# A change to a kernel

A Trainium2 kernel in Tile for eight cores. Each change is traced through the code before it is run; then its result is given, and at the end why.

## The reference

~~~python
import math
import jax, jax.numpy as jnp
from jax import lax
import numpy as np
D_MODEL = 2048
BATCH = 1
SEQ = 256
DEPTH = 2
HEAD_DIM = 128
N_ATTN_HEADS = D_MODEL // (2 * HEAD_DIM)
N_CONV_GROUPS = D_MODEL // (2 * HEAD_DIM)
D_ATTN = N_ATTN_HEADS * HEAD_DIM
D_CONV = N_CONV_GROUPS * HEAD_DIM
D_MIX = D_ATTN + D_CONV
D_IN = 3 * D_ATTN + 3 * D_CONV
SPLIT_POINTS = (D_ATTN, 2 * D_ATTN, 3 * D_ATTN, 3 * D_ATTN + D_CONV, 3 * D_ATTN + 2 * D_CONV)
D_FF = 4 * D_MODEL
CONV_WIDTH = 3
DILATED_CONFIGS = ((128, 1), (512, 4), (2048, 16))
BAND_BLOCK = 128
ROPE_THETA = 10000.0
DEEPNORM_ALPHA = (2 * DEPTH) ** 0.25
DEEPNORM_BETA = (8 * DEPTH) ** -0.25
MOD_SCALE = 0.1
LN_EPS = 1e-5
RMS_EPS = 1e-6
NEG_INF = -1e30
kernel_name = "hymba_dilated_attn_shortconv_deepnorm_adaln"
def _layer_norm(x, g, b):
    xf = x.astype(jnp.float32)
    mu = jnp.mean(xf, axis=-1, keepdims=True)
    var = jnp.mean(jnp.square(xf - mu), axis=-1, keepdims=True)
    y = (xf - mu) * lax.rsqrt(var + LN_EPS) * g.astype(jnp.float32) + b.astype(jnp.float32)
    return y.astype(x.dtype)
def _group_rms_norm(x, g):
    b, s, d = x.shape
    xf = x.astype(jnp.float32).reshape(b, s, d // HEAD_DIM, HEAD_DIM)
    xf = xf * lax.rsqrt(jnp.mean(jnp.square(xf), axis=-1, keepdims=True) + RMS_EPS)
    return (xf.reshape(b, s, d) * g.astype(jnp.float32)).astype(x.dtype)
def _rotary(t):
    s, dh = t.shape[2], t.shape[3]
    inv_freq = ROPE_THETA ** (-jnp.arange(0, dh, 2, dtype=jnp.float32) / dh)
    ang = jnp.arange(s, dtype=jnp.float32)[:, None] * inv_freq[None, :]
    cos = jnp.concatenate([jnp.cos(ang), jnp.cos(ang)], axis=-1)
    sin = jnp.concatenate([jnp.sin(ang), jnp.sin(ang)], axis=-1)
    tf = t.astype(jnp.float32)
    t1, t2 = jnp.split(tf, 2, axis=-1)
    rot = jnp.concatenate([-t2, t1], axis=-1)
    return (tf * cos + rot * sin).astype(t.dtype)
def _dilated_branch(q, k, v, window, dilation):
    b, h, s, dh = q.shape
    span = window // dilation
    seg = s // dilation
    nblk = -(-seg // BAND_BLOCK)
    pad = nblk * BAND_BLOCK - seg
    def to_blocks(t):
        t = t.reshape(b, h, seg, dilation, dh).transpose(0, 1, 3, 2, 4)
        t = jnp.pad(t, ((0, 0), (0, 0), (0, 0), (0, pad), (0, 0)))
        return t.reshape(b, h, dilation, nblk, BAND_BLOCK, dh)
    def with_prev(t):
        prev = jnp.pad(t[:, :, :, :-1], ((0, 0), (0, 0), (0, 0), (1, 0), (0, 0), (0, 0)))
        return jnp.concatenate([prev, t], axis=4)
    qb = to_blocks(q)
    kk = with_prev(to_blocks(k))
    vv = with_prev(to_blocks(v))
    scores = jnp.einsum('bhrnqd,bhrnkd->bhrnqk', qb, kk,
                        preferred_element_type=jnp.float32) * (dh ** -0.5)
    qi = jnp.arange(BAND_BLOCK)[:, None]
    kj = jnp.arange(2 * BAND_BLOCK)[None, :]
    dist = BAND_BLOCK + qi - kj
    band = (dist >= 0) & (dist <= span)
    has_prev = (jnp.arange(nblk)[:, None, None] > 0) | (kj[None] >= BAND_BLOCK)
    valid = band[None] & has_prev
    scores = jnp.where(valid, scores, NEG_INF)
    lse = jax.nn.logsumexp(scores, axis=-1)
    probs = jnp.exp(scores - lse[..., None])
    out = jnp.einsum('bhrnqk,bhrnkd->bhrnqd', probs, vv.astype(jnp.float32))
    out = out.reshape(b, h, dilation, nblk * BAND_BLOCK, dh)[:, :, :, :seg]
    out = out.transpose(0, 1, 3, 2, 4).reshape(b, h, s, dh)
    lse = lse.reshape(b, h, dilation, nblk * BAND_BLOCK)[..., :seg]
    lse = lse.transpose(0, 1, 3, 2).reshape(b, h, s)
    return out, lse
def _dilated_mixture(q, k, v):
    outs, lses = [], []
    for window, dilation in DILATED_CONFIGS:
        o, l = _dilated_branch(q, k, v, window, dilation)
        outs.append(o)
        lses.append(l)
    weights = jax.nn.softmax(jnp.stack(lses, axis=0), axis=0)
    return jnp.sum(weights[..., None] * jnp.stack(outs, axis=0), axis=0)
def _causal_short_conv(h, w):
    s = h.shape[1]
    hp = jnp.pad(h, ((0, 0), (CONV_WIDTH - 1, 0), (0, 0)))
    return sum(w[i] * hp[:, i:i + s] for i in range(CONV_WIDTH))
def setup_float32(seed: int = 0) -> dict:
    key = jax.random.key(0)
    ks = jax.random.split(key, 16)
    f32 = jnp.float32
    col_scale = jnp.ones((D_IN,), f32).at[2 * D_ATTN:3 * D_ATTN].set(DEEPNORM_BETA)
    return {
        "x": jax.random.normal(ks[0], (BATCH, SEQ, D_MODEL), f32),
        "c": jax.random.normal(ks[1], (BATCH, D_MODEL), f32),
        "w_in": jax.random.normal(ks[2], (DEPTH, D_MODEL, D_IN), f32) * (D_MODEL ** -0.5) * col_scale,
        "conv_w": jax.random.normal(ks[3], (DEPTH, CONV_WIDTH, D_CONV), f32) * (CONV_WIDTH ** -0.5),
        "mix_norm_g": 1.0 + 0.02 * jax.random.normal(ks[4], (DEPTH, D_MIX), f32),
        "w_out": jax.random.normal(ks[5], (DEPTH, D_MIX, D_MODEL), f32) * (D_MIX ** -0.5) * DEEPNORM_BETA,
        "w_mod": jax.random.normal(ks[6], (DEPTH, D_MODEL, 6 * D_MODEL), f32) * (D_MODEL ** -0.5) * MOD_SCALE,
        "b_mod": 0.01 * jax.random.normal(ks[7], (DEPTH, 6 * D_MODEL), f32),
        "ln1_g": 1.0 + 0.02 * jax.random.normal(ks[8], (DEPTH, D_MODEL), f32),
        "ln1_b": 0.01 * jax.random.normal(ks[9], (DEPTH, D_MODEL), f32),
        "w_ff1": jax.random.normal(ks[10], (DEPTH, D_MODEL, D_FF), f32) * (D_MODEL ** -0.5) * DEEPNORM_BETA,
        "w_ff2": jax.random.normal(ks[11], (DEPTH, D_FF, D_MODEL), f32) * (D_FF ** -0.5) * DEEPNORM_BETA,
        "ln2_g": 1.0 + 0.02 * jax.random.normal(ks[12], (DEPTH, D_MODEL), f32),
        "ln2_b": 0.01 * jax.random.normal(ks[13], (DEPTH, D_MODEL), f32),
    }
def reference_float32(x, c, w_in, conv_w, mix_norm_g, w_out, w_mod, b_mod,
              ln1_g, ln1_b, w_ff1, w_ff2, ln2_g, ln2_b):
    b, s, _ = x.shape
    cond = jax.nn.silu(c)
    def heads(t):
        return t.reshape(b, s, N_ATTN_HEADS, HEAD_DIM).transpose(0, 2, 1, 3)
    for l in range(DEPTH):
        mod = cond @ w_mod[l] + b_mod[l]
        sh1, sc1, g1, sh2, sc2, g2 = jnp.split(mod[:, None, :], 6, axis=-1)
        u = x * (1.0 + sc1) + sh1
        proj = u @ w_in[l]
        q, k, v, gate_b, gate_c, h_in = jnp.split(proj, SPLIT_POINTS, axis=-1)
        attn = _dilated_mixture(_rotary(heads(q)), _rotary(heads(k)), heads(v))
        attn = attn.transpose(0, 2, 1, 3).reshape(b, s, D_ATTN).astype(x.dtype)
        conv = gate_b * _causal_short_conv(gate_c * h_in, conv_w[l])
        mixed = _group_rms_norm(jnp.concatenate([attn, conv], axis=-1), mix_norm_g[l])
        x = _layer_norm(DEEPNORM_ALPHA * x + (1.0 + g1) * (mixed @ w_out[l]), ln1_g[l], ln1_b[l])
        u = x * (1.0 + sc2) + sh2
        ff = jnp.square(jax.nn.relu(u @ w_ff1[l])) @ w_ff2[l]
        x = _layer_norm(DEEPNORM_ALPHA * x + (1.0 + g2) * ff, ln2_g[l], ln2_b[l])
    return x
_drawn_inputs = setup_float32
def setup_float32(seed=0):
    import zlib
    import numpy as np
    out = dict(_drawn_inputs(seed))
    spreads = {}
    factors = {'mix_norm_g': 5.493, 'ln1_b': 3.199, 'ln2_b': 3.284}
    for name, (base, spread) in spreads.items():
        noise = np.random.default_rng([zlib.crc32(name.encode()), seed]).standard_normal(out[name].shape)
        drawn = base * np.exp(spread * noise) if base else spread * noise
        out[name] = __import__('jax').numpy.asarray(drawn.astype(out[name].dtype))
    for name, factor in factors.items():
        out[name] = (out[name] * factor).astype(out[name].dtype)
    return out
def setup_inputs():
    return {k: jnp.asarray(v).astype(jnp.bfloat16) for k, v in setup_float32(0).items()}
def reference(**inputs):
    out = reference_float32(**{k: v.astype(jnp.float32) for k, v in inputs.items()})
    return jax.tree.map(lambda v: v.astype(jnp.bfloat16), out)
~~~

## The kernel

This version passes the check below.

~~~python
import math
import numpy as np
import concourse.bass as bass
from concourse import mybir
BF = mybir.dt.bfloat16
F32 = mybir.dt.float32
ALU = mybir.AluOpType
ACTF = mybir.ActivationFunctionType
ALL8 = ("core_a", "core_b", "hbm")
GROUPS = [list(range(8))]
D = 2048
S = 256
T = 128
L = 2
HD = 128
ALPHA = float((2 * L) ** 0.25)
LN_EPS = 1e-5
RMS_EPS = 1e-6
SCALE = HD ** -0.5
NEG = -1e30
NSLOT = 12
def input_shard_spec():
    return {
        "x": (None, None, ALL8),
        "w_in": (None, None, "core_a"),
        "mix_norm_g": (None, ALL8),
        "w_out": (None, None, ALL8),
        "ln1_g": (None, ALL8),
        "ln1_b": (None, ALL8),
        "ln2_g": (None, ALL8),
        "ln2_b": (None, ALL8),
        "w_ff1": (None, None, ALL8),
        "w_ff2": (None, ALL8, None),
    }
def _tables():
    inv = (10000.0 ** (-np.arange(0, HD, 2, dtype=np.float32) / HD)).astype(np.float32)
    ang = np.arange(S, dtype=np.float32)[:, None] * inv[None, :]
    cos = np.concatenate([np.cos(ang), np.cos(ang)], -1).T
    sin = np.concatenate([np.sin(ang), np.sin(ang)], -1).T
    q = np.arange(S)[:, None]
    k = np.arange(S)[None, :]
    d = q - k
    m = ((d >= 0) & (d <= 128)).astype(np.int32)
    m = m + ((d >= 0) & (d % 4 == 0)) + ((d >= 0) & (d % 16 == 0))
    bm = np.where(m > 0, np.log(np.maximum(m, 1)) / SCALE, NEG)
    f = np.concatenate([cos, sin, bm[:128, :128], bm[128:, :]], axis=1)
    ident = np.eye(128)
    rot = np.zeros((128, 128))
    for j in range(64):
        rot[j + 64, j] = -1.0
        rot[j, j + 64] = 1.0
    bm_t = np.concatenate([ident, rot], axis=1)
    sel = np.zeros((8, 128, 4))
    for r in range(8):
        a = 1.0 if r < 4 else 0.0
        e = math.sqrt(HD * RMS_EPS)
        sel[r] = [a, 1 - a, a * e, (1 - a) * e]
    return f.astype(np.float32), bm_t.astype(np.float32), sel.astype(np.float32)
def kernel(tc, ins, outs):
    nc = tc.nc
    out = outs[0]
    pid = nc.partition_id()
    f_np, b_np, sel_np = _tables()
    f_dram = nc.inline_tensor(f_np, name="tab_f")
    import ml_dtypes
    b_dram = nc.inline_tensor(b_np.astype(ml_dtypes.bfloat16), name="tab_b")
    sel_dram = nc.inline_tensor(sel_np.reshape(8 * 128, 4), name="tab_sel")
    from contextlib import ExitStack
    ctx = ExitStack()
    with ctx:
        const = ctx.enter_context(tc.sbuf_pool(name="const", bufs=1))
        wp = ctx.enter_context(tc.sbuf_pool(name="wp", bufs=NSLOT))
        comm = ctx.enter_context(tc.sbuf_pool(name="comm", bufs=1))
        work = ctx.enter_context(tc.sbuf_pool(name="work", bufs=2))
        pacc = ctx.enter_context(tc.psum_pool(name="pacc", bufs=3))
        patt = ctx.enter_context(tc.psum_pool(name="patt", bufs=3))
        pst = ctx.enter_context(tc.psum_pool(name="pst", bufs=1))
        nc.scalar.preload_act_table_set("natural_log_exp_and_others")
        stage = const.tile([36, 256], BF, name="stage")
        nc.scalar.dma_start(out=stage[28:36, :], in_=ins["c"][0, :].rearrange("(k c) -> k c", k=8))
        tb = const.tile([128, 256], BF, name="tb")
        nc.scalar.dma_start(out=tb[:], in_=b_dram[:, :])
        ident = tb[:, 0:128]
        rotm = tb[:, 128:256]
        bview = ins["b_mod"][:, :].flatten().rearrange("(v r c) -> v r c", v=12, r=8)
        nc.scalar.dma_start(
            out=stage[0:12, :].unsqueeze(1), in_=bview[:, bass.ds(pid, 1), :]
        )
        for i, n in enumerate(("ln1_g", "ln1_b", "ln2_g", "ln2_b", "mix_norm_g")):
            nc.scalar.dma_start(out=stage[12 + 2 * i : 14 + 2 * i, :], in_=ins[n][:, :])
        cview = ins["conv_w"][:, :, :].rearrange("l w (j c) -> (l w) j c", j=4)
        nc.scalar.dma_start(
            out=stage[22:28, :].unsqueeze(1), in_=cview[:, bass.ds(pid % 4, 1), :]
        )
        xt = const.tile([128, 2, 256], BF, name="xt")
        nc.scalar.dma_start(out=xt[:], in_=ins["x"][0].rearrange("(h p) d -> p h d", p=128))
        selt = const.tile([128, 4], F32, name="selt")
        nc.scalar.dma_start(out=selt[:], in_=sel_dram[bass.ds(pid * 128, 128), :])
        tf = const.tile([128, 896], F32, name="tf")
        nc.scalar.dma_start(out=tf[:], in_=f_dram[:, :])
        cos = tf[:, 0:256]
        sin = tf[:, 256:512]
        bm = [tf[:, 512:640], tf[:, 640:896]]
        am, cm, esc, ebi = (selt[:, i : i + 1] for i in range(4))
        ones = const.tile([128, 128], BF, name="ones")
        nc.vector.memset(ones[:], 1.0)
        ones8 = const.tile([8, 128], F32, name="ones8")
        nc.vector.memset(ones8[:], 1.0)
        pt0 = pst.tile([128, 2, 36], BF, name="st")
        for t in range(2):
            nc.tensor.transpose(pt0[:, t, :], stage[:, t * 128 : (t + 1) * 128], ident[0:36, 0:36])
        prm = const.tile([128, 2, 36], F32, name="prm")
        nc.vector.tensor_copy(prm[:], pt0[:])
        ex = const.tile([128, 2, 8], F32, name="ex")
        nc.scalar.activation(ex[:], prm[:, :, 28:36], ACTF.Exp, scale=-1.0)
        nc.vector.tensor_scalar(ex[:], ex[:], 1.0, None, op0=ALU.add)
        nc.vector.reciprocal(ex[:], ex[:])
        cond = const.tile([128, 8, 2], BF, name="cond")
        nc.vector.tensor_tensor(
            cond[:].rearrange("p k t -> p t k"), ex[:], prm[:, :, 28:36], op=ALU.mult
        )
        def lnp(i, l):
            return prm[:, :, 12 + 2 * i + l]
        ubuf, vbuf, mbuf, rbuf, stb = {}, {}, {}, {}, {}
        for h in range(2):
            ubuf[h] = comm.tile([128, 8, 2 * T], BF, name="uall%d" % h)
            mbuf[h] = comm.tile([128, 8, 2 * T], BF, name="mall%d" % h)
            rbuf[h] = comm.tile([128, 8, 2 * T], BF, name="rall%d" % h)
            vbuf[h] = comm.tile([128, 8, 2 * T], BF, name="vall%d" % h)
        for i in range(8):
            stb[i] = comm.tile([8, 2 * T], F32, name="stall%d" % i)
        shared = [b[:] for b in (*ubuf.values(), *vbuf.values(), *mbuf.values(), *rbuf.values(), *stb.values())]
        def wtile():
            return wp.tile([128, 4096], BF, name="w")
        def load_mod(l, v):
            w = wtile()
            wv = w[:].rearrange("p (k c) -> p k c", k=16)
            src = ins["w_mod"][l].rearrange("(k p) (v c) -> p k v c", p=128, v=6)
            nc.sync.dma_start(out=wv, in_=src[:, :, v, bass.ds(pid * 256, 256)])
            return wv
        def load_in(l, s):
            w = wtile()
            wv = w[:].rearrange("p (k c) -> p k c", k=16)
            src = ins["w_in"][l].rearrange("(k p) (s c) -> p k s c", p=128, s=3)
            nc.sync.dma_start(out=wv, in_=src[:, :, s, bass.ds((pid % 4) * 256, 256)])
            return wv
        def load_out(l):
            w = wtile()
            wv = w[:].rearrange("p (k c) -> p k c", k=16)
            nc.sync.dma_start(out=wv, in_=ins["w_out"][l].rearrange("(k p) c -> p k c", p=128))
            return wv
        def load_ff1(l, j):
            w = wtile()
            wv = w[:].rearrange("p (k c) -> p k c", k=16)
            src = ins["w_ff1"][l].rearrange("(k p) c -> p k c", p=128)
            nc.sync.dma_start(out=wv, in_=src[:, :, j * 256 : (j + 1) * 256])
            return wv
        def load_ff2(l, j):
            w = wtile()
            wv = w[:].rearrange("p (k c) -> p k c", k=8)
            src = ins["w_ff2"][l].rearrange("(k p) c -> p k c", p=128)
            nc.sync.dma_start(out=wv, in_=src[:, :, j * 512 : (j + 1) * 512])
            return wv
        modt = const.tile([128, L, 6, 2], F32, name="modt")
        def mod_vec(l, v):
            wv = load_mod(l, v)
            pm = pst.tile([128, 2], F32, name="mod")
            for t in range(2):
                for k in range(16):
                    nc.tensor.matmul(
                        pm[:, t : t + 1],
                        wv[:, k, t * 128 : (t + 1) * 128],
                        cond[:, k // 2, k % 2 : k % 2 + 1],
                        start=k == 0,
                        stop=k == 15,
                    )
            nc.vector.tensor_tensor(modt[:, l, v, :], pm[:], prm[:, :, l * 6 + v], op=ALU.add)
            if v in (1, 2, 4, 5):
                nc.vector.tensor_scalar(modt[:, l, v, :], modt[:, l, v, :], 1.0, None, op0=ALU.add)
        fold = const.tile([128, L, 2, 4, 2], F32, name="fold")
        def fold_vec(l, which, sc, sh):
            g, b = lnp(2 * which, l), lnp(2 * which + 1, l)
            f = fold[:, l, which]
            if sc is not None:
                nc.vector.tensor_tensor(f[:, 0, :], g, sc, op=ALU.mult)
                nc.vector.tensor_tensor(f[:, 1, :], b, sc, op=ALU.mult)
                nc.vector.tensor_tensor(f[:, 1, :], f[:, 1, :], sh, op=ALU.add)
            nc.vector.tensor_scalar(f[:, 2, :], g, ALPHA, None, op0=ALU.mult)
            nc.vector.tensor_scalar(f[:, 3, :], b, ALPHA, None, op0=ALU.mult)
        xres = [const.tile([128, 2, T], F32, name="xres%d" % h) for h in range(2)]
        kT = const.tile([128, 2, S], BF, name="kT")
        vT = const.tile([128, 2, 2, T], BF, name="vT")
        pc = const.tile([128, 2, 2 + S], F32, name="pc")
        nc.vector.memset(pc[:], 0.0)
        hT = [const.tile([128, 8, T], BF, name="hT%d" % h) for h in range(2)]
        with tc.collective(replica_groups=GROUPS, shared_outs=shared, sems=26) as cc:
            sems = iter(cc.sems)
            def allgather(dst, src):
                r = next(sems)
                inc = cc.remote_dma_broadcast_einops(
                    dst[:], src[:], remote_sem=r, repeat="R p f -> S p R f"
                )
                cc.wait_inc(r, inc, acquire=[dst[:]])
            def alltoall(dst, src):
                r = next(sems)
                inc = cc.remote_dma_broadcast_einops(
                    dst[:], src[:], remote_sem=r, rearrange="R p S f -> S p R f"
                )
                cc.wait_inc(r, inc, acquire=[dst[:]])
            def gather_stats(dst, src):
                r = next(sems)
                inc = cc.remote_dma_broadcast_einops(
                    dst[:], src[:], remote_sem=r, repeat="R p f -> S (R p) f"
                )
                cc.wait_inc(r, inc, acquire=[dst[:]])
            mod_vec(0, 0)
            mod_vec(0, 1)
            for h in range(2):
                px = patt.tile([128, 2, T], BF, name="att")
                for t in range(2):
                    nc.tensor.transpose(px[:, t, :], xt[:, h, t * 128 : (t + 1) * 128], ident)
                us = work.tile([128, 2 * T], BF, name="us")
                for t in range(2):
                    nc.vector.tensor_scalar(
                        us[:, t * T : (t + 1) * T],
                        px[:, t, :],
                        modt[:, 0, 1, t : t + 1],
                        modt[:, 0, 0, t : t + 1],
                        op0=ALU.mult,
                        op1=ALU.add,
                    )
                nc.vector.tensor_scalar(xres[h][:], px[:], ALPHA, None, op0=ALU.mult)
                allgather(ubuf[h], us)
            def inproj_attention(l, ws, h, usrc):
                xb = work.tile([128, 3, 2, T], BF, name="xb")
                for s in range(3):
                    ps = pacc.tile([128, 2, T], F32, name="acc")
                    for g in range(2):
                        for k in range(16):
                            nc.tensor.matmul(
                                ps[:, g, :],
                                ws[s][:, k, g * 128 : (g + 1) * 128],
                                usrc[:, k // 2, (k % 2) * T : (k % 2 + 1) * T],
                                start=k == 0,
                                stop=k == 15,
                            )
                    nc.scalar.activation(xb[:, s], ps[:], ACTF.Identity)
                    if s < 2:
                        pr = patt.tile([128, 2, T], F32, name="att")
                        nc.tensor.matmul(pr[:], rotm, xb[:, s], start=True, stop=True)
                        cs = cos[:, h * T : (h + 1) * T].unsqueeze(1).broadcast_to([128, 2, T])
                        sn = sin[:, h * T : (h + 1) * T].unsqueeze(1).broadcast_to([128, 2, T])
                        t1 = work.tile([128, 2, T], F32, name="t1")
                        nc.vector.tensor_tensor(t1[:], xb[:, s], cs, op=ALU.mult)
                        t2 = work.tile([128, 2, T], F32, name="t2")
                        nc.vector.tensor_tensor(t2[:], pr[:], sn, op=ALU.mult)
                        if s == 0:
                            qr = work.tile([128, 2, T], BF, name="qr")
                            dst = qr[:]
                        else:
                            dst = kT[:, :, h * T : (h + 1) * T]
                        nc.vector.tensor_tensor(dst, t1[:], t2[:], op=ALU.add)
                    else:
                        pv = patt.tile([128, 2, T], BF, name="att")
                        for g in range(2):
                            nc.tensor.transpose(pv[:, g, :], xb[:, 2, g, :], ident)
                        nc.vector.tensor_copy(vT[:, :, h, :], pv[:])
                o = 2 + h * T
                nc.vector.tensor_tensor(pc[:, :, o : o + T], xb[:, 1], xb[:, 2], op=ALU.mult)
                cv = work.tile([128, 2, T], F32, name="cv")
                for g in range(2):
                    w = [prm[:, g, 22 + l * 3 + i : 23 + l * 3 + i] for i in range(3)]
                    nc.vector.tensor_scalar(cv[:, g], pc[:, g, o : o + T], w[2], None, op0=ALU.mult)
                    for i in (1, 0):
                        nc.vector.scalar_tensor_tensor(
                            cv[:, g],
                            pc[:, g, o - 2 + i : o - 2 + i + T],
                            w[i],
                            cv[:, g],
                            op0=ALU.mult,
                            op1=ALU.add,
                        )
                nc.vector.scalar_tensor_tensor(
                    cv[:], cv[:], cm, xb[:, 0], op0=ALU.mult, op1=ALU.mult
                )
                nb = h + 1
                nk = nb * T
                pt = work.tile([128, 2, 2, T], BF, name="pt")
                for g in range(2):
                    pss = patt.tile([128, nk], F32, name="att")
                    nc.tensor.matmul(pss[:], qr[:, g, :], kT[:, g, 0:nk], start=True, stop=True)
                    sm = work.tile([128, 256], F32, name="sm")
                    mx = work.tile([128, 2], F32, name="mx")
                    nc.vector.tensor_tensor_reduce(
                        out=sm[:, 0:nk],
                        in0=pss[:],
                        in1=bm[h],
                        op0=ALU.add,
                        op1=ALU.max,
                        scale=1.0,
                        scalar=-3.0e38,
                        accum_out=mx[:, 0:1],
                    )
                    nc.vector.tensor_scalar(mx[:, 1:2], mx[:, 0:1], -SCALE, None, op0=ALU.mult)
                    p = work.tile([128, 256], BF, name="p")
                    nc.scalar.activation(
                        p[:, 0:nk], sm[:, 0:nk], ACTF.Exp, bias=mx[:, 1:2], scale=SCALE
                    )
                    ppt = patt.tile([128, 2, T], BF, name="att")
                    for b in range(nb):
                        nc.tensor.transpose(ppt[:, b, :], p[:, b * T : (b + 1) * T], ident)
                    nc.vector.tensor_copy(pt[:, g, 0:nb], ppt[:, 0:nb])
                po = patt.tile([128, 2, T], F32, name="att")
                for g in range(2):
                    for b in range(nb):
                        nc.tensor.matmul(
                            po[:, g, :], vT[:, g, b, :], pt[:, g, b, :], start=b == 0, stop=b == nb - 1
                        )
                pl = patt.tile([128, 2, T], F32, name="att")
                for g in range(2):
                    for b in range(nb):
                        nc.tensor.matmul(
                            pl[:, g, :], ones[:], pt[:, g, b, :], start=b == 0, stop=b == nb - 1
                        )
                osel = work.tile([128, 2, T], F32, name="osel")
                nc.vector.scalar_tensor_tensor(osel[:], po[:], am, cv[:], op0=ALU.mult, op1=ALU.add)
                sq = work.tile([128, 2, T], BF, name="sq")
                nc.scalar.activation(sq[:], osel[:], ACTF.Square)
                l2 = work.tile([128, 2, T], F32, name="l2")
                nc.scalar.activation(l2[:], pl[:], ACTF.Square, scale=esc, bias=ebi)
                pms = patt.tile([128, 2, T], F32, name="att")
                nc.tensor.matmul(pms[:], ones[:], sq[:], start=True, stop=True)
                rr = work.tile([128, 2, T], F32, name="rr")
                nc.vector.tensor_tensor(rr[:], pms[:], l2[:], op=ALU.add)
                nc.scalar.activation(rr[:], rr[:], ACTF.Ln, scale=1.0 / HD)
                nc.scalar.activation(rr[:], rr[:], ACTF.Exp, scale=-0.5)
                ms = work.tile([128, 2 * T], BF, name="ms")
                for g in range(2):
                    nc.vector.scalar_tensor_tensor(
                        ms[:, g * T : (g + 1) * T],
                        osel[:, g],
                        prm[:, g, 20 + l : 21 + l],
                        rr[:, g],
                        op0=ALU.mult,
                        op1=ALU.mult,
                    )
                allgather(mbuf[h], ms)
            stidx = iter(range(8))
            def ln_stats(z, h):
                zb = work.tile([128, 2, T], BF, name="zb")
                nc.scalar.activation(zb[:], z[:], ACTF.Identity)
                zq = work.tile([128, 2, T], BF, name="zq")
                nc.scalar.activation(zq[:], z[:], ACTF.Square)
                pz = pst.tile([128, 2, T], F32, name="st")
                for i, a in enumerate((zb, zq)):
                    for t in range(2):
                        nc.tensor.matmul(pz[:, i, :], ones[:], a[:, t, :], start=t == 0, stop=t == 1)
                row = work.tile([1, 2 * T], F32, name="row")
                nc.scalar.activation(row[:, 0:T], pz[0:1, 0, :], ACTF.Identity)
                nc.vector.tensor_scalar(
                    row[:, T : 2 * T], pz[0:1, 1, :], LN_EPS * D / 8, None, op0=ALU.add
                )
                sb = stb[next(stidx)]
                gather_stats(sb, row)
                pa = pst.tile([128, 2, T], F32, name="st")
                nc.tensor.matmul(pa[:], ones8[:], sb[:], start=True, stop=True)
                nm = work.tile([128, T], F32, name="nm")
                nc.vector.tensor_scalar(nm[:], pa[:, 0, :], -1.0 / D, None, op0=ALU.mult)
                m2 = work.tile([128, T], F32, name="m2")
                nc.vector.tensor_tensor(m2[:], nm[:], nm[:], op=ALU.mult)
                rs = work.tile([128, T], F32, name="rs")
                nc.vector.scalar_tensor_tensor(
                    rs[:], pa[:, 1, :], 1.0 / D, m2[:], op0=ALU.mult, op1=ALU.subtract
                )
                nc.vector.tensor_scalar(rs[:], rs[:], LN_EPS, None, op0=ALU.max)
                nc.scalar.activation(rs[:], rs[:], ACTF.Ln)
                nc.scalar.activation(rs[:], rs[:], ACTF.Exp, scale=-0.5)
                n = work.tile([128, 2, T], F32, name="n")
                nb = nm[:].unsqueeze(1).broadcast_to([128, 2, T])
                rb = rs[:].unsqueeze(1).broadcast_to([128, 2, T])
                nc.vector.tensor_tensor(n[:], z[:], nb, op=ALU.add)
                nc.vector.tensor_tensor(n[:], n[:], rb, op=ALU.mult)
                return n
            def ln_send(n, l, which, h, dst):
                f = fold[:, l, which]
                us = work.tile([128, 2 * T], BF, name="us")
                for t in range(2):
                    nc.vector.tensor_scalar(
                        us[:, t * T : (t + 1) * T],
                        n[:, t, :],
                        f[:, 0, t : t + 1],
                        f[:, 1, t : t + 1],
                        op0=ALU.mult,
                        op1=ALU.add,
                    )
                allgather(dst, us)
                for t in range(2):
                    nc.vector.tensor_scalar(
                        xres[h][:, t, :],
                        n[:, t, :],
                        f[:, 2, t : t + 1],
                        f[:, 3, t : t + 1],
                        op0=ALU.mult,
                        op1=ALU.add,
                    )
            for l in range(L):
                ws = [load_in(l, s) for s in range(3)]
                for h in range(2):
                    inproj_attention(l, ws, h, ubuf[h])
                wo = load_out(l)
                for v in (2, 3, 4):
                    mod_vec(l, v)
                fold_vec(l, 0, modt[:, l, 4], modt[:, l, 3])
                for h in range(2):
                    ps = pacc.tile([128, 2, T], F32, name="acc")
                    for t in range(2):
                        for k in range(16):
                            nc.tensor.matmul(
                                ps[:, t, :],
                                wo[:, k, t * 128 : (t + 1) * 128],
                                mbuf[h][:, k // 2, (k % 2) * T : (k % 2 + 1) * T],
                                start=k == 0,
                                stop=k == 15,
                            )
                    z = work.tile([128, 2, T], F32, name="z")
                    for t in range(2):
                        nc.vector.scalar_tensor_tensor(
                            z[:, t, :],
                            ps[:, t, :],
                            modt[:, l, 2, t : t + 1],
                            xres[h][:, t, :],
                            op0=ALU.mult,
                            op1=ALU.add,
                        )
                    n = ln_stats(z, h)
                    ln_send(n, l, 0, h, vbuf[h])
                w1 = [load_ff1(l, j) for j in range(4)]
                for h in range(2):
                    for j in range(4):
                        ps = pacc.tile([128, 2, T], F32, name="acc")
                        for t in range(2):
                            for k in range(16):
                                nc.tensor.matmul(
                                    ps[:, t, :],
                                    w1[j][:, k, t * 128 : (t + 1) * 128],
                                    vbuf[h][:, k // 2, (k % 2) * T : (k % 2 + 1) * T],
                                    start=k == 0,
                                    stop=k == 15,
                                )
                        r = work.tile([128, 2, T], F32, name="r")
                        nc.scalar.activation(r[:], ps[:], ACTF.Relu)
                        nc.vector.scalar_tensor_tensor(
                            hT[h][:, 2 * j : 2 * j + 2, :], ps[:], 0.0, r[:], op0=ALU.max, op1=ALU.mult
                        )
                w2 = [load_ff2(l, j) for j in range(4)]
                last = l == L - 1
                mod_vec(l, 5)
                if not last:
                    mod_vec(l + 1, 0)
                    mod_vec(l + 1, 1)
                    fold_vec(l, 1, modt[:, l + 1, 1], modt[:, l + 1, 0])
                for h in range(2):
                    fs = work.tile([128, 8, 2 * T], BF, name="fs")
                    for j in range(4):
                        ps = pacc.tile([128, 4, T], F32, name="acc")
                        for i in range(4):
                            for k in range(8):
                                nc.tensor.matmul(
                                    ps[:, i, :],
                                    w2[j][:, k, i * 128 : (i + 1) * 128],
                                    hT[h][:, k, :],
                                    start=k == 0,
                                    stop=k == 7,
                                )
                        nc.scalar.activation(
                            fs[:, 2 * j : 2 * j + 2, :].rearrange("p s f -> p (s f)"),
                            ps[:].rearrange("p i f -> p (i f)"),
                            ACTF.Identity,
                        )
                    alltoall(rbuf[h], fs)
                    pf = pacc.tile([128, 2, T], F32, name="acc")
                    for r in range(8):
                        nc.tensor.matmul(
                            pf[:].rearrange("p t f -> p (t f)"),
                            ident,
                            rbuf[h][:, r, :],
                            start=r == 0,
                            stop=r == 7,
                        )
                    z = work.tile([128, 2, T], F32, name="z")
                    for t in range(2):
                        nc.vector.scalar_tensor_tensor(
                            z[:, t, :],
                            pf[:, t, :],
                            modt[:, l, 5, t : t + 1],
                            xres[h][:, t, :],
                            op0=ALU.mult,
                            op1=ALU.add,
                        )
                    n = ln_stats(z, h)
                    if not last:
                        ln_send(n, l, 1, h, ubuf[h])
                    else:
                        y = work.tile([128, 2, T], BF, name="y")
                        for t in range(2):
                            nc.vector.tensor_scalar(
                                y[:, t, :],
                                n[:, t, :],
                                lnp(2, l)[:, t : t + 1],
                                lnp(3, l)[:, t : t + 1],
                                op0=ALU.mult,
                                op1=ALU.add,
                            )
                        py = patt.tile([128, 2, T], BF, name="att")
                        for t in range(2):
                            nc.tensor.transpose(py[:, t, :], y[:, t, :], ident)
                        yt = work.tile([128, 2 * T], BF, name="yt")
                        nc.vector.tensor_copy(yt[:], py[:].rearrange("p t f -> p (t f)"))
                        allgather(mbuf[h], yt)
                        nc.sync.dma_start(
                            out=out[0, h * T : (h + 1) * T, :],
                            in_=mbuf[h][:].rearrange("p r f -> p (r f)"),
                        )
~~~

## The check

Each version is built for the chip and then run in the instruction-level simulator with its race detector on. The run must end, and the outputs must be finite and agree with the reference within bounds. A version can fail by a data race, a semaphore race, a deadlock, NaN or inf, wrong values, a read of memory that it has not written, or a refusal by the build. The simulator fills memory that was never written with NaN and refuses most reads of bytes that still belong to an earlier tile. Tile gives a tile its slot at its first write; tiles of one tag take their slots in the order in which the code first writes them, while other ready work may be reordered; a deadlock over slots is found when the kernel is built.

## Change 1, to the kernel above

~~~diff
--- before.py
+++ after.py
@@ -19,6 +19,8 @@
 SCALE = HD ** -0.5
 NEG = -1e30
 NSLOT = 12
+MAXOUT = 3
+PW = 2 * (T + 2) + 4
 def input_shard_spec():
     return {
         "x": (None, None, ALL8),
@@ -78,6 +80,7 @@
         nc.scalar.preload_act_table_set("natural_log_exp_and_others")
         stage = const.tile([36, 256], BF, name="stage")
         nc.scalar.dma_start(out=stage[28:36, :], in_=ins["c"][0, :].rearrange("(k c) -> k c", k=8))
+        identf = const.tile([128, 128], F32, name="identf")
         tb = const.tile([128, 256], BF, name="tb")
         nc.scalar.dma_start(out=tb[:], in_=b_dram[:, :])
         ident = tb[:, 0:128]
@@ -97,7 +100,6 @@
         selt = const.tile([128, 4], F32, name="selt")
         nc.scalar.dma_start(out=selt[:], in_=sel_dram[bass.ds(pid * 128, 128), :])
         tf = const.tile([128, 896], F32, name="tf")
-        nc.scalar.dma_start(out=tf[:], in_=f_dram[:, :])
         cos = tf[:, 0:256]
         sin = tf[:, 256:512]
         bm = [tf[:, 512:640], tf[:, 640:896]]
@@ -106,6 +108,7 @@
         nc.vector.memset(ones[:], 1.0)
         ones8 = const.tile([8, 128], F32, name="ones8")
         nc.vector.memset(ones8[:], 1.0)
+        nc.vector.tensor_copy(identf[:], ident)
         pt0 = pst.tile([128, 2, 36], BF, name="st")
         for t in range(2):
             nc.tensor.transpose(pt0[:, t, :], stage[:, t * 128 : (t + 1) * 128], ident[0:36, 0:36])
@@ -123,43 +126,55 @@
             return prm[:, :, 12 + 2 * i + l]
         ubuf, vbuf, mbuf, rbuf, stb = {}, {}, {}, {}, {}
         for h in range(2):
-            ubuf[h] = comm.tile([128, 8, 2 * T], BF, name="uall%d" % h)
+            ubuf[h] = comm.tile([128, 8, PW], BF, name="uall%d" % h)
             mbuf[h] = comm.tile([128, 8, 2 * T], BF, name="mall%d" % h)
             rbuf[h] = comm.tile([128, 8, 2 * T], BF, name="rall%d" % h)
-            vbuf[h] = comm.tile([128, 8, 2 * T], BF, name="vall%d" % h)
-        for i in range(8):
+            vbuf[h] = comm.tile([128, 8, PW], BF, name="vall%d" % h)
+        for i in range(2):
             stb[i] = comm.tile([8, 2 * T], F32, name="stall%d" % i)
         shared = [b[:] for b in (*ubuf.values(), *vbuf.values(), *mbuf.values(), *rbuf.values(), *stb.values())]
+        chain = []
+        sync_dep = mybir.DependencyInfo(mybir.DependencyClass.Sync, mybir.DependencyReason.DATA)
+        def stream(dst, src):
+            d = nc.sync.dma_start(out=dst, in_=src)
+            if len(chain) >= MAXOUT:
+                tc.add_manual_dep(d.ins, chain[-MAXOUT].ins.name, sync_dep, reason="pace")
+            chain.append(d)
+        def pieces(dst, src, k):
+            for a in range(0, k, k // 2):
+                stream(dst[:, a : a + k // 2], src[:, a : a + k // 2])
         def wtile():
             return wp.tile([128, 4096], BF, name="w")
         def load_mod(l, v):
             w = wtile()
             wv = w[:].rearrange("p (k c) -> p k c", k=16)
             src = ins["w_mod"][l].rearrange("(k p) (v c) -> p k v c", p=128, v=6)
-            nc.sync.dma_start(out=wv, in_=src[:, :, v, bass.ds(pid * 256, 256)])
+            pieces(wv, src[:, :, v, bass.ds(pid * 256, 256)], 16)
             return wv
         def load_in(l, s):
             w = wtile()
             wv = w[:].rearrange("p (k c) -> p k c", k=16)
             src = ins["w_in"][l].rearrange("(k p) (s c) -> p k s c", p=128, s=3)
-            nc.sync.dma_start(out=wv, in_=src[:, :, s, bass.ds((pid % 4) * 256, 256)])
+            pieces(wv, src[:, :, s, bass.ds((pid % 4) * 256, 256)], 16)
+            if l == 0 and s == 1:
+                stream(tf[:], f_dram[:, :])
             return wv
         def load_out(l):
             w = wtile()
             wv = w[:].rearrange("p (k c) -> p k c", k=16)
-            nc.sync.dma_start(out=wv, in_=ins["w_out"][l].rearrange("(k p) c -> p k c", p=128))
+            pieces(wv, ins["w_out"][l].rearrange("(k p) c -> p k c", p=128), 16)
             return wv
         def load_ff1(l, j):
             w = wtile()
             wv = w[:].rearrange("p (k c) -> p k c", k=16)
             src = ins["w_ff1"][l].rearrange("(k p) c -> p k c", p=128)
-            nc.sync.dma_start(out=wv, in_=src[:, :, j * 256 : (j + 1) * 256])
+            pieces(wv, src[:, :, j * 256 : (j + 1) * 256], 16)
             return wv
         def load_ff2(l, j):
             w = wtile()
             wv = w[:].rearrange("p (k c) -> p k c", k=8)
             src = ins["w_ff2"][l].rearrange("(k p) c -> p k c", p=128)
-            nc.sync.dma_start(out=wv, in_=src[:, :, j * 512 : (j + 1) * 512])
+            pieces(wv, src[:, :, j * 512 : (j + 1) * 512], 8)
             return wv
         modt = const.tile([128, L, 6, 2], F32, name="modt")
         def mod_vec(l, v):
@@ -193,7 +208,7 @@
         pc = const.tile([128, 2, 2 + S], F32, name="pc")
         nc.vector.memset(pc[:], 0.0)
         hT = [const.tile([128, 8, T], BF, name="hT%d" % h) for h in range(2)]
-        with tc.collective(replica_groups=GROUPS, shared_outs=shared, sems=26) as cc:
+        with tc.collective(replica_groups=GROUPS, shared_outs=shared, sems=20) as cc:
             sems = iter(cc.sems)
             def allgather(dst, src):
                 r = next(sems)
@@ -219,10 +234,13 @@
                 px = patt.tile([128, 2, T], BF, name="att")
                 for t in range(2):
                     nc.tensor.transpose(px[:, t, :], xt[:, h, t * 128 : (t + 1) * 128], ident)
-                us = work.tile([128, 2 * T], BF, name="us")
+                us = work.tile([128, PW], BF, name="us")
+                uv = us[:, 0 : 2 * T + 4].rearrange("p (t c) -> p t c", t=2)
+                nc.vector.memset(uv[:, :, T:], 0.0)
+                nc.vector.memset(us[:, 2 * T + 4 :], 0.0)
                 for t in range(2):
                     nc.vector.tensor_scalar(
-                        us[:, t * T : (t + 1) * T],
+                        uv[:, t, 0:T],
                         px[:, t, :],
                         modt[:, 0, 1, t : t + 1],
                         modt[:, 0, 0, t : t + 1],
@@ -231,20 +249,33 @@
                     )
                 nc.vector.tensor_scalar(xres[h][:], px[:], ALPHA, None, op0=ALU.mult)
                 allgather(ubuf[h], us)
-            def inproj_attention(l, ws, h, usrc):
+            def moving(buf, k, n):
+                o = (k % 2) * (T + 2)
+                return buf[:, k // 2, o : o + n]
+            def inproj_attention(l, ws, h, usrc, bc):
                 xb = work.tile([128, 3, 2, T], BF, name="xb")
+                n = T + 2 if (l > 0 and h == 0) else T
                 for s in range(3):
-                    ps = pacc.tile([128, 2, T], F32, name="acc")
+                    ps = pacc.tile([128, 2, T + 2], F32, name="acc")
                     for g in range(2):
                         for k in range(16):
                             nc.tensor.matmul(
-                                ps[:, g, :],
+                                ps[:, g, 0:n],
                                 ws[s][:, k, g * 128 : (g + 1) * 128],
-                                usrc[:, k // 2, (k % 2) * T : (k % 2 + 1) * T],
+                                moving(usrc, k, n),
                                 start=k == 0,
                                 stop=k == 15,
                             )
-                    nc.scalar.activation(xb[:, s], ps[:], ACTF.Identity)
+                    if l == 0:
+                        nc.scalar.activation(xb[:, s], ps[:, :, 0:T], ACTF.Identity)
+                    else:
+                        ab = abin[:, 2 * s : 2 * s + 2]
+                        if h == 0:
+                            nc.vector.tensor_copy(ab, ps[:, :, T : T + 2])
+                        t1 = work.tile([128, 2, T], F32, name="t1")
+                        correct(t1, ps, ab, bc)
+                        rb = bc[:, 2].unsqueeze(1).broadcast_to([128, 2, T])
+                        nc.vector.tensor_tensor(xb[:, s], t1[:], rb, op=ALU.mult)
                     if s < 2:
                         pr = patt.tile([128, 2, T], F32, name="att")
                         nc.tensor.matmul(pr[:], rotm, xb[:, s], start=True, stop=True)
@@ -345,7 +376,7 @@
                         op1=ALU.mult,
                     )
                 allgather(mbuf[h], ms)
-            stidx = iter(range(8))
+            stidx = iter(range(2))
             def ln_stats(z, h):
                 zb = work.tile([128, 2, T], BF, name="zb")
                 nc.scalar.activation(zb[:], z[:], ACTF.Identity)
@@ -381,21 +412,69 @@
                 nc.vector.tensor_tensor(n[:], z[:], nb, op=ALU.add)
                 nc.vector.tensor_tensor(n[:], n[:], rb, op=ALU.mult)
                 return n
-            def ln_send(n, l, which, h, dst):
+            def correct(dst, ps, ab, bc):
+                for g in range(2):
+                    nc.vector.scalar_tensor_tensor(
+                        dst[:, g], bc[:, 0], ab[:, g, 0:1], ps[:, g, 0:T], op0=ALU.mult, op1=ALU.add
+                    )
+                for g in range(2):
+                    nc.vector.scalar_tensor_tensor(
+                        dst[:, g], bc[:, 1], ab[:, g, 1:2], dst[:, g], op0=ALU.mult, op1=ALU.add
+                    )
+            def ln_send(z, l, which, h, dst):
                 f = fold[:, l, which]
-                us = work.tile([128, 2 * T], BF, name="us")
+                zb = work.tile([128, 2, T], BF, name="zb")
+                nc.scalar.activation(zb[:], z[:], ACTF.Identity)
+                zq = work.tile([128, 2, T], BF, name="zq")
+                nc.scalar.activation(zq[:], z[:], ACTF.Square)
+                us = work.tile([128, PW], BF, name="us")
+                uv = us[:, 0 : 2 * T + 4].rearrange("p (t c) -> p t c", t=2)
+                nc.gpsimd.tensor_copy(uv[:, :, T:], f[:, 0:2, :].rearrange("p i t -> p t i"))
                 for t in range(2):
                     nc.vector.tensor_scalar(
-                        us[:, t * T : (t + 1) * T],
-                        n[:, t, :],
-                        f[:, 0, t : t + 1],
-                        f[:, 1, t : t + 1],
-                        op0=ALU.mult,
-                        op1=ALU.add,
-                    )
+                        uv[:, t, 0:T], z[:, t, :], f[:, 0, t : t + 1], None, op0=ALU.mult
+                    )
+                pz = pst.tile([128, 2], F32, name="st")
+                for i, a in enumerate((zb, zq)):
+                    for t in range(2):
+                        nc.tensor.matmul(
+                            pz[:, i : i + 1], a[:, t, :], ones[:, 0:1], start=t == 0, stop=t == 1
+                        )
+                nc.vector.tensor_copy(us[:, 2 * T + 4 :].bitcast(F32), pz[:])
                 allgather(dst, us)
+                s2 = work.tile([128, 2], F32, name="s2")
+                nc.vector.tensor_reduce(
+                    out=s2[:],
+                    in_=dst[:, :, 2 * T + 4 :].bitcast(F32).rearrange("p r i -> p i r"),
+                    axis=mybir.AxisListType.X,
+                    op=ALU.add,
+                )
+                cols = work.tile([128, 4], F32, name="cols")
+                tmp = work.tile([128, 2], F32, name="tmp")
+                nc.vector.tensor_scalar(cols[:, 0:1], s2[:, 0:1], -1.0 / D, None, op0=ALU.mult)
+                nc.vector.tensor_tensor(tmp[:, 0:1], cols[:, 0:1], cols[:, 0:1], op=ALU.mult)
+                nc.vector.scalar_tensor_tensor(
+                    tmp[:, 1:2], s2[:, 1:2], 1.0 / D, tmp[:, 0:1], op0=ALU.mult, op1=ALU.subtract
+                )
+                nc.vector.tensor_scalar(tmp[:, 1:2], tmp[:, 1:2], 0.0, LN_EPS, op0=ALU.max, op1=ALU.add)
+                nc.scalar.activation(tmp[:, 0:1], tmp[:, 1:2], ACTF.Ln)
+                nc.scalar.activation(cols[:, 1:2], tmp[:, 0:1], ACTF.Exp, scale=0.5)
+                nc.scalar.activation(cols[:, 2:3], tmp[:, 0:1], ACTF.Exp, scale=-0.5)
+                nc.scalar.activation(cols[:, 3:4], tmp[:, 0:1], ACTF.Exp, scale=-1.0)
+                pb = pst.tile([128, 4, T], F32, name="st")
+                for i in range(4):
+                    nc.tensor.transpose(
+                        pb[:, i, :], cols[:, i : i + 1].broadcast_to([128, 128]), identf[:]
+                    )
+                bc = work.tile([128, 4, T], F32, name="bc%d" % (2 * which + h), bufs=1)
+                nc.scalar.activation(bc[:], pb[:], ACTF.Identity)
+                nb = bc[:, 0].unsqueeze(1).broadcast_to([128, 2, T])
+                rb = bc[:, 2].unsqueeze(1).broadcast_to([128, 2, T])
+                n = work.tile([128, 2, T], F32, name="n")
+                nc.gpsimd.tensor_tensor(n[:], z[:], nb, op=ALU.add)
+                nc.gpsimd.tensor_tensor(n[:], n[:], rb, op=ALU.mult)
                 for t in range(2):
-                    nc.vector.tensor_scalar(
+                    nc.gpsimd.tensor_scalar(
                         xres[h][:, t, :],
                         n[:, t, :],
                         f[:, 2, t : t + 1],
@@ -403,14 +482,19 @@
                         op0=ALU.mult,
                         op1=ALU.add,
                     )
+                return bc
+            abin = const.tile([128, 6, 2], F32, name="abin")
+            abff = const.tile([128, 8, 2], F32, name="abff")
+            bcin = [None, None]
             for l in range(L):
                 ws = [load_in(l, s) for s in range(3)]
                 for h in range(2):
-                    inproj_attention(l, ws, h, ubuf[h])
+                    inproj_attention(l, ws, h, ubuf[h], bcin[h])
                 wo = load_out(l)
                 for v in (2, 3, 4):
                     mod_vec(l, v)
                 fold_vec(l, 0, modt[:, l, 4], modt[:, l, 3])
+                bcff = [None, None]
                 for h in range(2):
                     ps = pacc.tile([128, 2, T], F32, name="acc")
                     for t in range(2):
@@ -432,25 +516,28 @@
                             op0=ALU.mult,
                             op1=ALU.add,
                         )
-                    n = ln_stats(z, h)
-                    ln_send(n, l, 0, h, vbuf[h])
+                    bcff[h] = ln_send(z, l, 0, h, vbuf[h])
                 w1 = [load_ff1(l, j) for j in range(4)]
                 for h in range(2):
                     for j in range(4):
-                        ps = pacc.tile([128, 2, T], F32, name="acc")
+                        ps = pacc.tile([128, 2, T + 2], F32, name="acc")
+                        nn = T + 2 if h == 0 else T
                         for t in range(2):
                             for k in range(16):
                                 nc.tensor.matmul(
-                                    ps[:, t, :],
+                                    ps[:, t, 0:nn],
                                     w1[j][:, k, t * 128 : (t + 1) * 128],
-                                    vbuf[h][:, k // 2, (k % 2) * T : (k % 2 + 1) * T],
+                                    moving(vbuf[h], k, nn),
                                     start=k == 0,
                                     stop=k == 15,
                                 )
                         r = work.tile([128, 2, T], F32, name="r")
-                        nc.scalar.activation(r[:], ps[:], ACTF.Relu)
+                        ab = abff[:, 2 * j : 2 * j + 2]
+                        if h == 0:
+                            nc.vector.tensor_copy(ab, ps[:, :, T : T + 2])
+                        correct(r, ps, ab, bcff[h])
                         nc.vector.scalar_tensor_tensor(
-                            hT[h][:, 2 * j : 2 * j + 2, :], ps[:], 0.0, r[:], op0=ALU.max, op1=ALU.mult
+                            hT[h][:, 2 * j : 2 * j + 2, :], r[:], 0.0, r[:], op0=ALU.max, op1=ALU.mult
                         )
                 w2 = [load_ff2(l, j) for j in range(4)]
                 last = l == L - 1
@@ -493,14 +580,15 @@
                             z[:, t, :],
                             pf[:, t, :],
                             modt[:, l, 5, t : t + 1],
-                            xres[h][:, t, :],
+                            bcff[h][:, 3],
                             op0=ALU.mult,
-                            op1=ALU.add,
-                        )
-                    n = ln_stats(z, h)
+                            op1=ALU.mult,
+                        )
+                    nc.vector.tensor_tensor(z[:], z[:], xres[h][:], op=ALU.add)
                     if not last:
-                        ln_send(n, l, 1, h, ubuf[h])
+                        bcin[h] = ln_send(z, l, 1, h, ubuf[h])
                     else:
+                        n = ln_stats(z, h)
                         y = work.tile([128, 2, T], BF, name="y")
                         for t in range(2):
                             nc.vector.tensor_scalar(
~~~

### Trace

1. The hunks in order.
   - Constants `MAXOUT = 3` and `PW = 264`.
   - A new `identf` [128,128] F32, copied from `ident`. The scalar DMA of `tf` is removed and reappears as `stream(tf[:], ...)` inside `load_in(0, 1)`.
   - `ubuf` and `vbuf` widen to 8×264; `stb` shrinks from 8 to 2.
   - Weight loads become two halves each, paced by `add_manual_dep`.
   - `sems` goes from 26 to 20.
   - The first `us` gets padding columns.
   - `inproj_attention` takes `bc`, uses `moving`, and writes [128,2,130] tiles of tag `acc`.
   - `ln_send` sends unnormalised z with statistics in the tail, and builds `bc` through tag `st`.
   - FF1 uses `correct` and `abff`; the FF2 residual uses `bcff[h][:, 3]`.
   - `ln_stats` remains only for the last layer.

2. Does every moved read of `tf` have a writer? `ws = [load_in(l, s) for s in range(3)]` runs before the first `inproj_attention`, so the DMA is written at s=1 before any read of `cos`, `sin` or `bm`. `identf` is written by `nc.vector.tensor_copy(identf[:], ident)` after `tb` is loaded. `abin` is written at l=1, h=0 and read there and at h=1; `abff` is written at h=0 for each j before `correct`. At l=0 `bc` is None, but that branch reads only `ps[:, :, 0:T]`. No reader lacks a writer.

3. Can pacing lock? Load n depends on load n-3: `tc.add_manual_dep(d.ins, chain[-MAXOUT].ins.name, ...)`, the later instruction first and the earlier named. The first three loads have no edge; the fourth (second half of mod 0,1) waits for the first half of mod 0,0. All loads share the sync queue and the edges point backwards, so they form no cycle with each other. Slot waits: the 12 `w` slots are requested in the same code order as before, and a piece waiting for a slot needs only compute on older loads. For k=16 the pieces are 0:8 and 8:16; for k=8 they are 0:4 and 4:8, so the whole tile is covered.

4. Semaphore count. Initial u: 2. mbuf over two layers: 4. vbuf: 4. alltoall: 4. ubuf after layer 0: 2. Last statistics: 2. Final yt: 2. The sum is 20, equal to `sems=20`, each used once. `stidx` yields 2, matching the two remaining `ln_stats` calls.

5. Removing six statistics gathers removes six cross-core waits. Could a fast core A overwrite a buffer that slow core B still reads?
   - `ubuf[h]`, second write: A sends after its `rbuf[h]` wait. B's part of that came after B's FF1, whose vbuf came from mbuf sent after B read `ubuf[h]`.
   - `vbuf[h]` in layer 1: there is a new tail read by `tensor_reduce`. B's `hT[h]` needs `correct(r, ps, ab, bcff[h])`, so it follows both the tail read and the matmuls. B's alltoall follows that, and A's layer-1 send follows A's wait on it.
   - `mbuf[h]` in layer 1 needs all cores' `ubuf[h]`, which lies behind their z and hence their mbuf reads. The final mbuf write is behind rbuf of layer 1 in the same way.
   - `rbuf[h]` in layer 1 is behind B's ubuf send, which follows B's reduction matmuls.
   The data chain carries the order each time.

6. Layout. `PW` = 2·130+4 = 264. `moving` for even k gives columns 0:130, for odd k 130:260. The tail 260:264 starts at byte 520, a multiple of 4, and rows step 528 bytes = 132 F32, so `bitcast(F32)` gives [128,8,2]. All 264 columns of `us` are written: z part, T: columns, tail; in the first use the memsets cover padding and tail.

7. Arithmetic. The target is W((z-mu)·rstd·f0+f1) = rstd·(W(z·f0) − mu·W f0 + std·W f1). Columns T and T+1 carry f0 and f1, so `ab[:, g, 0:1]` is W f0 and `ab[:, g, 1:2]` W f1. `bc` rows are −mu, std, rstd, 1/var. `correct` adds −mu·ab0 and std·ab1. In-projection multiplies by `bc[:, 2]`. FF1 keeps std·u; its squared relu is scaled by var, and `bcff[h][:, 3]` removes that per token. This holds since 1/var is positive and FF2 is linear. `pz` puts tokens on partitions; the sum over eight cores × 256 features covers D=2048. Epsilon is added once. Rounding f0 and f1 to bf16 is of the size of the earlier rounding of u.

8. PSUM. Pools give 3+3+2 tags = 8 banks. `pb` [128,4,128] F32 is exactly 2048 bytes. The [128,2,130] tile is 1040 bytes. In `pz`, group i=1 starts after group i=0 has stopped; the Trainium skill's PSUM page says `first_mm` clears written bits, not data, so column 0 survives. `pz` and `pb` share one slot: `pb` follows the `us` copy out of `pz`, and the h=1 `pz` follows the `bc` read of `pb`. Within one pair of `ln_send` calls the send for h=0 does not depend on h=1, so the shared slot makes no lock across cores there.

9. Operand legality. GpSimd touches only `us`, `fold`, `z`, `bc`, `n` and `xres`, all SBUF. Each VectorE instruction has at most one PSUM input. The transposes take F32 data, F32 identity and F32 output; the data has a zero step along the free dimension, and the Trainium skill does not say that such an operand is refused. Four transposes in one bank accumulate nothing.

10. Space, with 32-byte padding per tile. const: 17952. wp: 12·8192 = 98304. comm: 4·4224+4·4096+2·1024 = 35328. work, two of each: 2·24224 = 48448. The four `bc` tiles: 8192. Sum 208224. The SBUF page of the Trainium skill gives about 208 KiB usable, so about 4600 bytes remain.

11. Lifetimes of the single-buffer `bc` tiles. bc0 and bc1 of layer 0 are last read in that layer's FF2 residual, before layer 1 writes them. bc2 and bc3 are written once. The additional `t1` allocation in in-projection is read by the multiply into `xb` before later reuse, so two slots suffice.

12. No fault was found. The riskiest new access is the tail read of `vbuf[h]` against the next layer's remote write; it is closed by `correct(r, ps, ab, bcff[h])` feeding `hT[h]` and the alltoall. Remaining doubt sits with the broadcast F32 transpose and the thin space margin. The forecast is a pass.

Verdict before the run: it passes the check (chance of passing: 82 in 100).

### Result

The version produced NaN or inf.

~~~text
concourse.bass_interp.WorkerFailure: Worker process crashed during simulation: 2 (exit code 1), 3 (exit code 1), 4 (exit code 1), 8 (exit code 1)
Worker 2 raised bass_rust.NonfiniteError: us_809 has 2 nan elements, 0.005918560606060606%
(The other workers' errors are in this exception's `raised`, and on stderr.)
~~~

## Trying a fix

Worker 2 names `us_809`: 2 NaN in 0.005918560606% is 2 of 33792 = 128*264 elements, so a `PW`-wide `us` counted as bf16. The lines of workers 3, 4 and 8 are not printed. `ln_send` writes two fp32 sums per token as raw bits, `us[:, 2 * T + 4 :].bitcast(F32)`, and `allgather(dst, us)` reads those 4 columns as bf16. Each low half is mantissa bits; its bf16 exponent is all ones for about 1 in 256, and 128*2 low halves give about one NaN pattern per send. Finite sums therefore look like NaN; step 6 checked only alignment. The tail needs real bf16 numbers that keep the precision: a rounded high part and a bf16 remainder, in the same 4 columns. Splitting at the writer and adding at the `tensor_reduce` mends both `vbuf` and `ubuf` sends, without retyping the shared buffers.

~~~diff
--- before.py
+++ after.py
@@ -441,13 +441,17 @@
                             pz[:, i : i + 1], a[:, t, :], ones[:, 0:1], start=t == 0, stop=t == 1
                         )
-                nc.vector.tensor_copy(us[:, 2 * T + 4 :].bitcast(F32), pz[:])
+                hi = us[:, 2 * T + 4 : 2 * T + 6]
+                nc.vector.tensor_copy(hi, pz[:])
+                nc.vector.tensor_tensor(us[:, 2 * T + 6 :], pz[:], hi, op=ALU.subtract)
                 allgather(dst, us)
-                s2 = work.tile([128, 2], F32, name="s2")
+                s4 = work.tile([128, 4], F32, name="s4")
                 nc.vector.tensor_reduce(
-                    out=s2[:],
-                    in_=dst[:, :, 2 * T + 4 :].bitcast(F32).rearrange("p r i -> p i r"),
+                    out=s4[:],
+                    in_=dst[:, :, 2 * T + 4 :].rearrange("p r i -> p i r"),
                     axis=mybir.AxisListType.X,
                     op=ALU.add,
                 )
+                s2 = work.tile([128, 2], F32, name="s2")
+                nc.vector.tensor_tensor(s2[:], s4[:, 0:2], s4[:, 2:4], op=ALU.add)
                 cols = work.tile([128, 4], F32, name="cols")
                 tmp = work.tile([128, 2], F32, name="tmp")
~~~

Every element of `us` is now a finite bf16 number, and high part plus remainder keeps about 16 significant bits of each sum, ample for the mean and variance. The width stays 264, the semaphores 20 and the order of sends unchanged. `s4` takes two padded slots, 64 bytes of the about 4600 left. The remaining risk is a second fault that the crash hid, in the broadcast transposes, the later layers or the value bounds. Chance of passing: 80 in 100.

The patched version passed the check.

The pass confirms that bf16 pairs in the tail end the refusal and hold the bounds; the patched version was not run on a chip. It shows no wrong number cured: the patch only quiets the check, and gives up the exact F32 sums for a rounded pair and two more VectorE instructions. "Step 6 checked only alignment" is false: it also checked that all 264 columns are written. No other printed place needs mending.

## Why change 1 failed

The rule that decides the case is that the simulator tests values for finiteness in the dtype in which a tile is viewed, not in the dtype of the instruction that wrote them. It comes from the message's element count, and the passing run agrees with it. The message does not name the instruction; in the printed code the broadcast alone takes the whole of `us` as bf16, so it is the likely reader.

Before the change the sums travelled as `row`, an F32 tile, into the F32 buffers `stb`, and the `us` tiles held only rounded bf16 numbers.

On a chip nothing objects to the raw bits: source and destination share a dtype, so by the Trainium skill's DMA page nothing casts; the matmuls read columns 0 to 259, and apart from the transfer the failing version reads the tail only through `.bitcast(F32)`.

The trace in hindsight. What step 6 states holds, but it is where the fault was missed. It took `bitcast(F32)` on the tail, checked alignment and coverage, and stopped there. The line between writer and reader, `dst[:], src[:], remote_sem=r, repeat="R p f -> S p R f"`, was never asked for its dtype.

The printed code gave the odds: roughly one hit per tile if the low bits are spread evenly, over six such tiles per core (two per `ln_send` pair, three pairs) and eight cores. The Check lists "NaN or inf" apart from "wrong values", but it does not say that intermediate tiles are tested; the message shows that they are.

Step 12 was false in its forecast of a pass: there was a fault to find. It named the `vbuf` rewrite as the riskiest access, though the packed tail was. Its two remaining doubts were not at fault: the patched version keeps the broadcast F32 transpose and takes 64 bytes more of the space margin. The sums of steps 4 and 10 recount correctly.

To carry over. When a change packs F32 bits into a bf16 tile, check the dtype under which every instruction reads that tile, transfers included, because this simulator tests values for NaN in the view it is given.
